# First FFN input: modulation computed as per-feature columns on a pre-transposed, normalised x

A Trainium2 kernel in Tile, reviewed for correctness before it was run.

## The reference

~~~python
import math
import jax, jax.numpy as jnp
from jax import lax
import numpy as np
D_MODEL = 1024
BATCH = 1
SEQ = 256
DEPTH = 2
N_MIXERS = 2
N_LAYERS_A = (DEPTH + 1) // 2
N_LAYERS_B = DEPTH // 2
D_FF = 2752
FFN_HALF = 0.5
ROPE_THETA = 500000.0
ROT_FRAC = 4
Q_BLOCK = 128
EPS = 1e-6
N_MOD = 9
A_HEADS = 16
A_HEAD_DIM = 64
A_KV_DIM = 64
IDX_HEADS = 8
IDX_DIM = 64
TOPK_MAX = 256
A_Q = A_HEADS * A_HEAD_DIM
A_IN = A_Q + 2 * A_KV_DIM + IDX_HEADS * IDX_DIM + IDX_DIM + IDX_HEADS
B_HEADS = 8
B_HEAD_DIM = 64
B_V_DIM = 2 * B_HEAD_DIM
B_QK = 2 * B_HEADS * B_HEAD_DIM
B_IN = 2 * B_QK + B_HEADS * B_V_DIM
kernel_name = "hybrid_dsa_diffattn_macaron_adaln"
def rmsnorm(x, g):
    xf = x.astype(jnp.float32)
    y = xf * lax.rsqrt(jnp.mean(xf * xf, axis=-1, keepdims=True) + EPS)
    return (y * g.astype(jnp.float32)).astype(x.dtype)
def modulate(h, shift, scale):
    return h * (1.0 + scale[:, None, :]) + shift[:, None, :]
def swiglu(h, w_gate, w_up, w_down):
    return (jax.nn.silu(h @ w_gate) * (h @ w_up)) @ w_down
def rope_tables(positions, head_dim):
    rot = head_dim // ROT_FRAC
    inv = ROPE_THETA ** (-jnp.arange(0, rot, 2, dtype=jnp.float32) / rot)
    ang = positions.astype(jnp.float32)[..., None] * inv
    return jnp.cos(ang), jnp.sin(ang)
def apply_rope(x, cos, sin):
    half = cos.shape[-1]
    rot = 2 * half
    shp = cos.shape[:2] + (1,) * (x.ndim - 3) + (half,)
    cos = cos.reshape(shp)
    sin = sin.reshape(shp)
    x1 = x[..., :half].astype(jnp.float32)
    x2 = x[..., half:rot].astype(jnp.float32)
    xr = jnp.concatenate([x1 * cos - x2 * sin, x2 * cos + x1 * sin], axis=-1)
    return jnp.concatenate([xr.astype(x.dtype), x[..., rot:]], axis=-1)
def dsa_mixer(h, w_in, w_out, cos, sin):
    B, S, _ = h.shape
    top_k = min(TOPK_MAX, S // 4)
    proj = h @ w_in
    o1 = A_Q
    o2 = o1 + A_KV_DIM
    o3 = o2 + A_KV_DIM
    o4 = o3 + IDX_HEADS * IDX_DIM
    o5 = o4 + IDX_DIM
    q = apply_rope(proj[..., :o1].reshape(B, S, A_HEADS, A_HEAD_DIM), cos, sin)
    k = apply_rope(proj[..., o1:o2], cos, sin)
    v = proj[..., o2:o3]
    qi = apply_rope(proj[..., o3:o4].reshape(B, S, IDX_HEADS, IDX_DIM), cos, sin)
    ki = apply_rope(proj[..., o4:o5], cos, sin)
    wi = proj[..., o5:].astype(jnp.float32) * (IDX_HEADS ** -0.5 * IDX_DIM ** -0.5)
    ki32 = ki.astype(jnp.float32)
    key_pos = jnp.arange(S)
    scale = A_HEAD_DIM ** -0.5
    gather = jax.vmap(lambda arr, ids: arr[ids])
    def block(i):
        start = i * Q_BLOCK
        t = start + jnp.arange(Q_BLOCK)
        q_b = lax.dynamic_slice_in_dim(q, start, Q_BLOCK, axis=1)
        qi_b = lax.dynamic_slice_in_dim(qi, start, Q_BLOCK, axis=1)
        wi_b = lax.dynamic_slice_in_dim(wi, start, Q_BLOCK, axis=1)
        logits = jnp.einsum('bthd,bsd->bths', qi_b.astype(jnp.float32), ki32)
        score = jnp.einsum('bth,bths->bts', wi_b, jax.nn.relu(logits))
        causal = key_pos[None, :] <= t[:, None]
        score = jnp.where(causal[None], score, -jnp.inf)
        _, idx = lax.top_k(score, top_k)
        k_sel = gather(k, idx).astype(jnp.float32)
        v_sel = gather(v, idx).astype(jnp.float32)
        s = jnp.einsum('bthd,btkd->bhtk', q_b.astype(jnp.float32), k_sel) * scale
        valid = idx <= t[None, :, None]
        s = jnp.where(valid[:, None], s, -jnp.inf)
        p = jax.nn.softmax(s, axis=-1)
        o = jnp.einsum('bhtk,btkd->bthd', p, v_sel)
        return o.reshape(B, Q_BLOCK, A_HEADS * A_KV_DIM).astype(h.dtype)
    out = lax.map(block, jnp.arange(S // Q_BLOCK))
    out = jnp.transpose(out, (1, 0, 2, 3)).reshape(B, S, A_HEADS * A_KV_DIM)
    return out @ w_out
def diff_mixer(h, w_in, w_out, lam, subln_g, cos, sin, layer_idx):
    B, S, _ = h.shape
    lam_init = 0.8 - 0.6 * math.exp(-0.3 * layer_idx)
    proj = h @ w_in
    q = apply_rope(proj[..., :B_QK].reshape(B, S, 2, B_HEADS, B_HEAD_DIM), cos, sin)
    k = apply_rope(proj[..., B_QK:2 * B_QK].reshape(B, S, 2, B_HEADS, B_HEAD_DIM), cos, sin)
    v = proj[..., 2 * B_QK:].reshape(B, S, B_HEADS, B_V_DIM)
    lam32 = lam.astype(jnp.float32)
    lam_val = (jnp.exp(jnp.sum(lam32[0] * lam32[1])) - jnp.exp(jnp.sum(lam32[2] * lam32[3]))
               + lam_init)
    k32 = k.astype(jnp.float32)
    v32 = v.astype(jnp.float32)
    key_pos = jnp.arange(S)
    scale = B_HEAD_DIM ** -0.5
    def block(i):
        start = i * Q_BLOCK
        t = start + jnp.arange(Q_BLOCK)
        q_b = lax.dynamic_slice_in_dim(q, start, Q_BLOCK, axis=1).astype(jnp.float32)
        s = jnp.einsum('btchd,bschd->bchts', q_b, k32) * scale
        causal = key_pos[None, :] <= t[:, None]
        s = jnp.where(causal, s, -jnp.inf)
        p = jax.nn.softmax(s, axis=-1)
        a = p[:, 0] - lam_val * p[:, 1]
        o = jnp.einsum('bhts,bshe->bthe', a, v32)
        o = rmsnorm(o, subln_g) * (1.0 - lam_init)
        return o.reshape(B, Q_BLOCK, B_HEADS * B_V_DIM).astype(h.dtype)
    out = lax.map(block, jnp.arange(S // Q_BLOCK))
    out = jnp.transpose(out, (1, 0, 2, 3)).reshape(B, S, B_HEADS * B_V_DIM)
    return out @ w_out
def setup_inputs(seed: int = 0) -> dict:
    key = jax.random.key(seed)
    ks = jax.random.split(key, 18)
    f32 = jnp.float32
    def nrm(k, shape, fan_in, scale=1.0):
        return jax.random.normal(k, shape, f32) * (scale * fan_in ** -0.5)
    x = jax.random.normal(ks[0], (BATCH, SEQ, D_MODEL), f32)
    c = jax.random.normal(ks[1], (BATCH, D_MODEL), f32)
    offsets = jax.random.randint(ks[2], (BATCH, 1), 0, 1024, dtype=jnp.int32)
    positions = offsets + jnp.arange(SEQ, dtype=jnp.int32)[None, :]
    return {
        "x": x,
        "c": c,
        "positions": positions,
        "ada_w": nrm(ks[3], (DEPTH, D_MODEL, N_MOD * D_MODEL), D_MODEL, 0.5),
        "ada_b": 0.02 * jax.random.normal(ks[4], (DEPTH, N_MOD * D_MODEL), f32),
        "pre_norm": 1.0 + 0.05 * jax.random.normal(ks[5], (DEPTH, 3, D_MODEL), f32),
        "post_norm": 1.0 + 0.05 * jax.random.normal(ks[6], (DEPTH, 3, D_MODEL), f32),
        "ffn_w_gate": nrm(ks[7], (DEPTH, 2, D_MODEL, D_FF), D_MODEL),
        "ffn_w_up": nrm(ks[8], (DEPTH, 2, D_MODEL, D_FF), D_MODEL),
        "ffn_w_down": nrm(ks[9], (DEPTH, 2, D_FF, D_MODEL), D_FF),
        "dsa_w_in": nrm(ks[10], (N_LAYERS_A, D_MODEL, A_IN), D_MODEL),
        "dsa_w_out": nrm(ks[11], (N_LAYERS_A, A_HEADS * A_KV_DIM, D_MODEL), A_HEADS * A_KV_DIM),
        "diff_w_in": nrm(ks[12], (N_LAYERS_B, D_MODEL, B_IN), D_MODEL),
        "diff_w_out": nrm(ks[13], (N_LAYERS_B, B_HEADS * B_V_DIM, D_MODEL), B_HEADS * B_V_DIM),
        "diff_lambda": 0.1 * jax.random.normal(ks[14], (N_LAYERS_B, 4, B_HEAD_DIM), f32),
        "diff_subln": 1.0 + 0.05 * jax.random.normal(ks[15], (N_LAYERS_B, B_V_DIM), f32),
    }
def reference(x, c, positions, ada_w, ada_b, pre_norm, post_norm, ffn_w_gate, ffn_w_up,
              ffn_w_down, dsa_w_in, dsa_w_out, diff_w_in, diff_w_out, diff_lambda, diff_subln):
    cos, sin = rope_tables(positions, A_HEAD_DIM)
    cond = jax.nn.silu(c)
    for i in range(DEPTH):
        mod = cond @ ada_w[i] + ada_b[i]
        sh0, sc0, g0, sh1, sc1, g1, sh2, sc2, g2 = jnp.split(mod, N_MOD, axis=-1)
        h = modulate(rmsnorm(x, pre_norm[i, 0]), sh0, sc0)
        y = swiglu(h, ffn_w_gate[i, 0], ffn_w_up[i, 0], ffn_w_down[i, 0])
        x = x + FFN_HALF * g0[:, None, :] * rmsnorm(y, post_norm[i, 0])
        h = modulate(rmsnorm(x, pre_norm[i, 1]), sh1, sc1)
        j = i // N_MIXERS
        if i % N_MIXERS == 0:
            y = dsa_mixer(h, dsa_w_in[j], dsa_w_out[j], cos, sin)
        else:
            y = diff_mixer(h, diff_w_in[j], diff_w_out[j], diff_lambda[j], diff_subln[j],
                           cos, sin, i)
        x = x + g1[:, None, :] * rmsnorm(y, post_norm[i, 1])
        h = modulate(rmsnorm(x, pre_norm[i, 2]), sh2, sc2)
        y = swiglu(h, ffn_w_gate[i, 1], ffn_w_up[i, 1], ffn_w_down[i, 1])
        x = x + FFN_HALF * g2[:, None, :] * rmsnorm(y, post_norm[i, 2])
    return x
_drawn_inputs = setup_inputs
def setup_inputs(seed=0):
    import zlib
    import numpy as np
    out = dict(_drawn_inputs(seed))
    spreads = {}
    factors = {}
    for name, (base, spread) in spreads.items():
        noise = np.random.default_rng([zlib.crc32(name.encode()), seed]).standard_normal(out[name].shape)
        drawn = base * np.exp(spread * noise) if base else spread * noise
        out[name] = __import__('jax').numpy.asarray(drawn.astype(out[name].dtype))
    for name, factor in factors.items():
        out[name] = (out[name] * factor).astype(out[name].dtype)
    return out
~~~

## The kernel before

This version passed the check below.

Parts that the change does not touch are left out, as marked.

~~~python
import math
from contextlib import ExitStack
import concourse.bass as bass
import concourse.tile as tile
from concourse import mybir
from concourse._compat import with_exitstack
F32 = mybir.dt.float32
F32R = mybir.dt.float32r
I32 = mybir.dt.int32
AF = mybir.ActivationFunctionType
OP = mybir.AluOpType
AX = mybir.AxisListType
PSUM = bass.MemoryType.PSUM
D = 1024
DFF = 2752
EPS = 1e-6
EPS_COL = 0.032
INV_FREQ = [500000.0 ** (-i / 16.0) for i in range(0, 16, 2)]
NEG = -1e30
LAM_INIT = 0.8 - 0.6 * math.exp(-0.3 * 1)
HALF = 480
JOINT = [[960, 512], [1472, 512], [1984, 512], [2496, 256]]
LAG = 5
WBUFS = 7
RAWBUFS = 5
URGENT = 300
LAGX = 2
LAGN = 3
FDEL = [1, 3]
SETUP = [54, 60]
APRI = 0
TPRI = [200, 200]
BGSTART = [29, 2, 0, 0, 0, 4]
BGEND = [2, 2, 6, 5, 6, 0]
PEJ = [3, 2, 2, 3]
PIECES = [(i * 256, 256) for i in range(4)]
BIGBUFS = 11
MODBUFS = 5
BGCUM = [20, 24, 40, 55, 60, 64]
def bcast_rows(ap, n):
    return bass.AP(tensor=ap.tensor, offset=ap.offset, ap=[[0, 128], [1, n]])
@with_exitstack
def trunk(ctx, tc, x, c, positions, ada_w, ada_b, pre_norm, post_norm, ffn_w_gate, ffn_w_up,
          ffn_w_down, dsa_w_in, dsa_w_out, diff_w_in, diff_w_out, diff_lambda, diff_subln, out):
    nc = tc.nc
    consts = ctx.enter_context(tc.tile_pool(name="consts", bufs=1))
    wpool = ctx.enter_context(tc.tile_pool(name="wpool", bufs=WBUFS))
    rawp = ctx.enter_context(tc.tile_pool(name="rawp", bufs=RAWBUFS))
    actp = ctx.enter_context(tc.tile_pool(name="actp", bufs=1))
    tmpp = ctx.enter_context(tc.tile_pool(name="tmpp", bufs=4))
    small = ctx.enter_context(tc.tile_pool(name="small", bufs=2))
    psum = ctx.enter_context(tc.tile_pool(name="psum", bufs=1, space=PSUM))
    def urgent():
        return tc.high_priority(offset=URGENT)
    def tmp(name, shape=(128, 1024), dt=F32):
        return tmpp.tile(list(shape), dt, name=name, tag="tmp")
    def big(name, shape, dt=F32):
        return actp.tile(list(shape), dt, name=name, tag="big", bufs=BIGBUFS)
    def acc_tile(name):
        return psum.tile([128, 2, 512], F32, name=name, tag="acc", bufs=2)
    def tr_tile(name):
        return psum.tile([128, 4, 128], F32, name=name, tag="tr", bufs=2)
    def s_tile(name):
        return psum.tile([128, 4, 128], F32, name=name, tag="sc", bufs=2)
    def half(hf):
        return slice(hf * 512, (hf + 1) * 512)
    def flat(t):
        return t.rearrange("p a b -> p (a b)")
    HT = consts.tile([128, 2, 2, 8, 128], F32R, name="HT")
    crow = consts.tile([128, 8], F32, name="crow")
    nc.sync.dma_start(crow, c.rearrange("o (p j) -> (o p) j", j=8))
    X = []
    for t in range(2):
        xt = consts.tile([128, D + 2], F32, name=f"x{t}")
        nc.vector.memset(xt[:, D:D + 2], EPS_COL)
        X.append(xt)
    epsc = consts.tile([128, 1], F32, name="epsc")
    nc.vector.memset(epsc, EPS)
    jp = tmp("jp", (128, 128), I32)
    nc.gpsimd.iota(jp, pattern=[[1, 128]], base=0, channel_multiplier=-1)
    ident = consts.tile([128, 128], F32, name="ident")
    nc.vector.tensor_scalar(ident, jp, 0.0, None, op0=OP.is_equal)
    negc = consts.tile([128, 256], F32, name="negc")
    nc.vector.memset(negc[:, 0:128], 0.0)
    nc.vector.tensor_scalar(negc[:, 128:256], jp, 0.0, -NEG, op0=OP.is_gt, op1=OP.mult)
    ones = consts.tile([128, 128], F32, name="ones")
    nc.vector.memset(ones, 1.0)
    onesr = consts.tile([128, 128], F32R, name="onesr")
    nc.vector.tensor_copy(onesr, ones)
    mhalf = consts.tile([128, 8], F32, name="mhalf")
    nc.vector.memset(mhalf, -0.5)
    scond = consts.tile([128, 8], F32, name="scond")
    nc.scalar.activation(scond, crow, AF.Silu)
    cos2 = consts.tile([128, 2, 16], F32, name="cos2")
    sin2 = consts.tile([128, 2, 16], F32, name="sin2")
    lamneg = consts.tile([128, 1], F32, name="lamneg")
    sublnc = consts.tile([128, 1], F32, name="sublnc")
    def setup_rope():
        pi = small.tile([128, 2], I32, name="pi", bufs=1)
        nc.sync.dma_start(pi, positions.rearrange("o (t p) -> p (o t)", p=128))
        pf = small.tile([128, 2], F32, name="pf", bufs=1)
        nc.vector.tensor_copy(pf, pi)
        invf = small.tile([128, 8], F32, name="invf", bufs=1)
        for i in range(8):
            nc.vector.memset(invf[:, i:i + 1], INV_FREQ[i])
        ang = small.tile([128, 2, 8], F32, name="ang", bufs=1)
        for t in range(2):
            nc.vector.tensor_scalar(ang[:, t, :], invf, pf[:, t:t + 1], None, op0=OP.mult)
        kk = small.tile([128, 2, 8], F32, name="kk", bufs=1)
        magic = 12582912.0
        nc.vector.tensor_scalar(kk, ang, 1.0 / (2 * math.pi), magic, op0=OP.mult, op1=OP.add)
        nc.vector.tensor_scalar(kk, kk, magic, None, op0=OP.subtract)
        c1 = 6.28125
        c2 = math.floor((2 * math.pi - c1) * 2 ** 19) / 2 ** 19
        c3 = 2 * math.pi - c1 - c2
        for cc in (c1, c2, c3):
            nc.vector.scalar_tensor_tensor(ang, kk, -cc, ang, op0=OP.mult, op1=OP.add)
        nc.vector.tensor_scalar(ang, ang, math.pi, -math.pi, op0=OP.min, op1=OP.max)
        an = small.tile([128, 2, 8], F32, name="an", bufs=1)
        nc.vector.tensor_scalar(an, ang, -1.0, None, op0=OP.mult)
        nc.vector.tensor_tensor(an, an, ang, op=OP.max)
        nc.vector.tensor_scalar(an, an, -1.0, math.pi / 2, op0=OP.mult, op1=OP.add)
        nc.scalar.activation(sin2[:, :, 8:16], ang, AF.Sin)
        nc.scalar.activation(cos2[:, :, 0:8], an, AF.Sin)
        nc.vector.tensor_copy(cos2[:, :, 8:16], cos2[:, :, 0:8])
        nc.vector.tensor_scalar(sin2[:, :, 0:8], sin2[:, :, 8:16], -1.0, None, op0=OP.mult)
    def setup_diff():
        lb = small.tile([128, 4, 64], F32, name="lb", bufs=1)
        nc.sync.dma_start(lb.rearrange("p a b -> p (a b)"), bcast_rows(diff_lambda, 256))
        pr = small.tile([128, 2, 64], F32, name="lpr", bufs=1)
        nc.vector.tensor_tensor(pr, lb[:, 0:4:2, :], lb[:, 1:4:2, :], op=OP.mult)
        sm = small.tile([128, 2], F32, name="lsm", bufs=1)
        nc.vector.tensor_reduce(sm, pr, AX.X, OP.add)
        nc.scalar.activation(sm, sm, AF.Exp)
        nc.vector.tensor_tensor(lamneg, sm[:, 1:2], sm[:, 0:1], op=OP.subtract)
        nc.vector.tensor_scalar(lamneg, lamneg, -LAM_INIT, None, op0=OP.add)
        nc.sync.dma_start(sublnc, diff_subln.rearrange("o d -> d o"))
        nc.vector.tensor_scalar(sublnc, sublnc, 1.0 - LAM_INIT, None, op0=OP.mult)
    blocks = []
    block_of = []
    def add_matrix(w, k_tot, c0, n, r0=0):
        for k0 in range(0, k_tot, 256):
            rows = min(256, k_tot - k0)
            for j in range((rows + 127) // 128):
                block_of.append((len(blocks), j))
            blocks.append((w, r0 + k0, rows, c0, n, False))
    def add_joint(w, c0, n):
        rows = 128 * 1024 // n
        for k0 in range(0, D, rows):
            block_of.append((len(blocks), 0))
            blocks.append((w, k0, rows, c0, n, True))
    def add_ffn(l, s):
        gate, up, down = ffn_w_gate[l, s], ffn_w_up[l, s], ffn_w_down[l, s]
        if (l, s) == (0, 0):
            for k0 in range(0, D, 256):
                b = len(blocks)
                block_of.extend([(b, 0), (b + 1, 0), (b, 1), (b + 1, 1)])
                blocks.append((gate, k0, 256, 0, 2 * HALF, False))
                blocks.append((up, k0, 256, 0, HALF, False))
            add_matrix(up, D, HALF, HALF)
        else:
# ... lines 162 to 179 left out
    W = {}
    def halves_of(raw, hl):
        nc.scalar.copy(hl[0], raw)
        nc.vector.tensor_tensor(hl[1], raw, hl[0].bitcast(F32), op=OP.subtract)
    def make_block(b):
        w, k0, rows, c0, n, joint = blocks[b]
        src = w[k0:k0 + rows, c0:c0 + n]
        if joint:
            raw = rawp.tile([128, rows // 128, n], F32, name="raw", tag="raw")
            nc.sync.dma_start(raw, src.rearrange("(j p) n -> p j n", p=128))
            hl = wpool.tile([128, 2, rows // 128, n], F32R, name="wj", tag="whl")
            halves_of(raw, (hl[:, 0], hl[:, 1]))
            return [hl]
        raw = rawp.tile([128, 2, 1024], F32, name="raw", tag="raw")
        full = rows // 128
        rest = rows - full * 128
        nc.sync.dma_start(raw[:, 0:full, 0:n], src[0:full * 128].rearrange("(j p) n -> p j n", p=128))
        if rest:
            for p in (0, 64):
                nc.sync.dma_start(raw[p:p + 64, full, 0:n], src[full * 128:rows])
        made = []
        for j in range(full + (1 if rest else 0)):
            r = 128 if j < full else rest
            hl = wpool.tile([128, 2, 1024], F32R, name="whl", tag="whl")
            nc.scalar.copy(hl[:, 0, 0:n], raw[:, j, 0:n])
            nc.vector.tensor_tensor(hl[0:r, 1, 0:n], raw[0:r, j, 0:n], hl[0:r, 0, 0:n].bitcast(F32), op=OP.subtract)
            made.append(hl)
        return made
    def weight(i):
        b, j = block_of[i]
        if b not in W:
            W[b] = make_block(b)
        return W[b][j]
    pos = [0, 0]
    def mm(t, acc, a_hl, k, halves, first, last, rows=128):
        w = weight(pos[t])
        pos[t] += 1
        hi = a_hl[0:rows, 0, k, :]
        lo = a_hl[:, 1, k, :]
        seq = []
        if rows == 128:
            steps = ((hi, 0, 128), (hi, 1, 128), (lo, 0, 128))
        else:
            steps = ((a_hl[:, 0, k, :], 0, 128), (hi, 1, rows))
        for lhs, part, r in steps:
            c0 = 0
            for hf, n in enumerate(halves):
                seq.append((hf, lhs, w[0:r, part, c0:c0 + n], n))
                c0 += n
        if last:
            seq.sort(key=lambda m: m[0])
        seen = set()
        for i, (hf, lhs, rhs, n) in enumerate(seq):
            nc.tensor.matmul(acc[:, hf, 0:n], lhs, rhs, start=(first and hf not in seen),
                             stop=(last and i % 3 == 2))
            seen.add(hf)
    def mm_joint(acc, k0, n, first, last):
        w = weight(pos[0])
        pos[0] += 1
# ... lines 239 to 242 left out
        for j in range(kt):
            for b in range(nb):
                for i, (wp, hp) in enumerate(((0, 0), (0, 1), (1, 0))):
                    nc.tensor.matmul(a[:, b, :], w[:, wp, j, b * 128:(b + 1) * 128], HT[:, :, hp, k0 + j, :],
                                     start=(first and j == 0 and i == 0 and b % 2 == 0),
                                     stop=(last and j == kt - 1 and i == 2), skip_group_check=True)
    MOD = {}
    def mod_tile(n, name):
        MOD.setdefault(n, {})[name] = t = consts.tile([128, D], F32, name=name, tag="mod", bufs=MODBUFS)
        return t
    def ada_items(n, part):
        l, s = divmod(n, 3)
        c0 = (3 * s + part) * D
        box = {}
        def begin():
            box["a"] = a = mod_tile(n, ("sh", "g", "pg")[part])
            nc.gpsimd.memset(a, 0.0)
            nc.sync.dma_start(a[0:1, :], ada_b[l:l + 1, c0:c0 + 1024])
        def go(i):
            raw = rawp.tile([128, 2, 1024], F32, name="araw", tag="raw")
            nc.sync.dma_start(raw, ada_w[l, :, c0:c0 + 1024].rearrange("(p j) n -> p j n", j=8)[:, 2 * i:2 * i + 2, :])
            a = box["a"]
            with tc.high_priority(offset=APRI):
                for j in range(2):
                    nc.vector.scalar_tensor_tensor(a, raw[:, j, :], scond[:, 2 * i + j:2 * i + j + 1], a,
                                                   op0=OP.mult, op1=OP.add)
        def end():
            a = box["a"]
            hl = rawp.tile([128, 2, 1024], F32R, name="ahl", tag="raw")
            if part:
                pb = tmp("pnb")
                nc.sync.dma_start(pb, bcast_rows((post_norm if part == 2 else pre_norm)[l, s], D))
            nc.scalar.copy(hl[:, 0, :], a)
            nc.vector.tensor_tensor(hl[:, 1, :], a, hl[:, 0, :].bitcast(F32), op=OP.subtract)
            m = a
            for hf in range(2):
                sl = half(hf)
                ps = tr_tile("ps_m")
                nc.tensor.matmul(flat(ps), onesr, hl[:, 0, sl], start=True, stop=False)
                nc.tensor.matmul(flat(ps), onesr, hl[:, 1, sl], start=False, stop=True)
                if part == 0:
                    nc.scalar.copy(m[:, sl], flat(ps))
                elif part == 1:
                    nc.vector.scalar_tensor_tensor(m[:, sl], flat(ps), 1.0, pb[:, sl], op0=OP.add, op1=OP.mult)
                else:
                    nc.vector.scalar_tensor_tensor(m[:, sl], flat(ps), 1.0 if s == 1 else 0.5, pb[:, sl],
                                                   op0=OP.mult, op1=OP.mult)
        def item(i):
            if i == 0:
                begin()
            go(i)
            if i == 3:
                end()
        return [lambda i=i: item(i) for i in range(4)]
    def first_part(q):
        f0, n = PIECES[q]
        c = slice(f0, f0 + n)
        m = MOD[0]
        if q == 0:
            m["rows"] = big("abrow", (4, 2, 256))
            nc.sync.dma_start(m["rows"], ada_b[0:1, 0:2048].rearrange("o (a q n) -> (o q) a n", a=2, n=256))
            mod_tile(0, "g")
            mod_tile(0, "sh")
            m["pn"] = big("pnb0", (128, 1024))
        raws = []
        for i in range(4):
            raw = big("fraw", (128, 2, 2, n))
            src = ada_w[0, :, 0:2048].rearrange("(p j) (a n) -> p j a n", j=8, a=2)
            for part in range(2):
                nc.sync.dma_start(raw[:, :, part, :], src[:, 2 * i:2 * i + 2, part, c])
            raws.append(raw)
        if f0 % 512 == 0:
            nc.sync.dma_start(m["pn"][:, f0:f0 + 512], bcast_rows(pre_norm[0, 0, f0:f0 + 512], 512))
        pn = m["pn"][:, c]
        a = tmp("facc", (128, 2, n))
        ps = flat(tr_tile("ps_mod0"))[:, 0:2 * n]
        r = f0 // 256
        nc.tensor.matmul(ps, ident[0:4, r:r + 1].to_broadcast([4, 128]),
                         m["rows"][:, :, f0 % 256:f0 % 256 + n], start=True, stop=False)
        for j in range(8):
            rj = raws[j // 2][:, j % 2]
            sj = scond[:, j:j + 1]
            if j == 0:
                nc.vector.tensor_scalar(a, rj, sj, None, op0=OP.mult)
            elif j >= 8 - PEJ[q]:
                nc.tensor.matmul(ps, sj.to_broadcast([128, 128]), flat(rj), start=False, stop=False)
            else:
                nc.vector.scalar_tensor_tensor(a, rj, sj, a, op0=OP.mult, op1=OP.add)
        nc.tensor.matmul(ps, ones, flat(a), start=False, stop=True)
        nc.vector.scalar_tensor_tensor(m["g"][:, c], ps[:, n:2 * n], 1.0, pn, op0=OP.add, op1=OP.mult)
        nc.scalar.copy(m["sh"][:, c], ps[:, 0:n])
    def rstd_of(ss, n, name):
        r = small.tile([128, 8], F32, name=name, tag="rstd", bufs=4)
        nc.vector.tensor_scalar(r[:, 0:n], ss, EPS, None, op0=OP.add)
        nc.gpsimd.tensor_tensor(r[:, 0:n], r[:, 0:n], mhalf[:, 0:n], op=OP.pow)
        return r
    def split(dst, part, src, rows=128):
        nc.scalar.copy(dst[0:rows, 0, part, :], src)
        nc.vector.tensor_tensor(dst[0:rows, 1, part, :], src, dst[0:rows, 0, part, :].bitcast(F32),
                                op=OP.subtract)
    def normed(t):
        xt = X[t]
        ss = small.tile([128, 2], F32, name="ss", tag="ss", bufs=4)
        r = small.tile([128, 1], F32, name="rstd", tag="rstd1", bufs=4)
        for hf, w in enumerate((512, 513)):
            junk = tmp("junk", (128, 513))
            nc.scalar.activation(junk[:, 0:w], xt[:, hf * 512:hf * 512 + w], AF.Square, scale=1.0 / 32,
                                 accum_out=ss[:, hf:hf + 1])
        nc.scalar.activation(r, ss[:, 0:1], AF.Identity, bias=ss[:, 1:2])
        nc.gpsimd.tensor_tensor(r, r, mhalf[:, 0:1], op=OP.pow)
        return r, HT[:, t]
    def modulated(n, t, r, hT, k0, m):
        c = slice(k0 * 128, (k0 + m) * 128)
        h = tmp("h", (128, m * 128))
        nc.vector.tensor_tensor(h, X[t][:, c], MOD[n]["g"][:, c], op=OP.mult)
        nc.vector.scalar_tensor_tensor(h, h, r, MOD[n]["sh"][:, c], op0=OP.mult, op1=OP.add)
        ps = tr_tile("ps_x")
        for j in range(m):
            nc.tensor.transpose(ps[:, j, :], h[:, j * 128:(j + 1) * 128], ident)
        split(hT, slice(k0, k0 + m), ps[:, 0:m, :])
    FIRST = {}
    def first_h(t, k):
        for q, (f0, n) in enumerate(PIECES):
            if f0 == k * 128 and q not in FIRST:
                FIRST[q] = True
                first_part(q)
                if q == 0:
                    FIRST["x"] = []
                    for u in range(2):
                        nc.sync.dma_start(X[u][:, 0:D], x[0, u * 128:(u + 1) * 128, :])
                        FIRST["x"].append(normed(u))
                for u in range(2):
                    modulated(0, u, *FIRST["x"][u], k, n // 128)
        return FIRST["x"][t][1]
    def prenorm(t, n):
        r, hT = normed(t)
        for q in range(2):
            modulated(n, t, r, hT, 4 * q, 4)
        return hT
    def transposed(hT, src, q, scale=None):
        ps = tr_tile("ps_a")
        for j in range(4):
            k = 4 * q + j
            nc.tensor.transpose(ps[:, j, :], src[:, k * 128:(k + 1) * 128], ident)
        if scale is None:
            split(hT, slice(4 * q, 4 * q + 4), ps)
        else:
            c = slice(4 * q, 4 * q + 4)
            nc.scalar.activation(hT[:, 0, c, :], ps, AF.Copy, scale=scale)
            nc.vector.scalar_tensor_tensor(hT[:, 1, c, :], ps, scale, hT[:, 0, c, :].bitcast(F32),
                                           op0=OP.mult, op1=OP.subtract)
    def postnorm(t, y, n, last=False):
        ss = small.tile([128, 2], F32, name="ssy", tag="ssy", bufs=4)
        r = small.tile([128, 1], F32, name="rstdy", tag="rstd1", bufs=4)
        u = tmp("u")
        for hf in range(2):
            junk = tmp("junk", (128, 513))
            nc.scalar.activation(junk[:, 0:512], y[:, hf, :], AF.Square, scale=1.0 / 32, accum_out=ss[:, hf:hf + 1])
            if hf == 0:
                nc.scalar.activation(ss[:, 0:1], ss[:, 0:1], AF.Identity, bias=epsc)
        nc.scalar.activation(r, ss[:, 0:1], AF.Identity, bias=ss[:, 1:2])
        nc.gpsimd.tensor_tensor(r, r, mhalf[:, 0:1], op=OP.pow)
        for hf in range(2):
            nc.vector.tensor_tensor(u[:, half(hf)], y[:, hf, :], MOD[n]["pg"][:, half(hf)], op=OP.mult)
        for hf in range(2):
            h = half(hf)
            nc.vector.scalar_tensor_tensor(X[t][:, h], u[:, h], r, X[t][:, h], op0=OP.mult, op1=OP.add)
            if last:
                nc.sync.dma_start(out[0, t * 128:(t + 1) * 128, h], X[t][:, h])
    def matmuls(t, acc, a_hl, halves, k_tiles=8):
        for k in range(k_tiles):
            yield
            mm(t, acc, a_hl, k, halves, k == 0, k == k_tiles - 1)
    JOINED = {}
    def ffn(t, n):
        acts = []
        def gated(act_f, w):
            nb = (w + 127) // 128
            aT = big("ffa", (128, 2, 4, 128), F32R)
            ps = tr_tile("ps_act")
            full = w // 128
            for j in range(nb):
                nc.tensor.transpose(ps[:, j, :], act_f[:, j * 128:j * 128 + 128], ident)
            nc.scalar.copy(aT[:, 0, 0:nb, :], ps[:, 0:nb, :])
            nc.vector.tensor_tensor(aT[:, 1, 0:full, :], ps[:, 0:full, :], aT[:, 0, 0:full, :].bitcast(F32),
                                    op=OP.subtract)
            if full < nb:
                nc.vector.tensor_tensor(aT[64:128, 0, full, :], ps[64:128, full, :],
                                        aT[64:128, 0, full, :].bitcast(F32), op=OP.subtract)
            for j in range(nb):
                acts.append((aT[:, :, j:j + 1, :], min(128, w - j * 128)))
        if n:
            with urgent():
                hT = prenorm(t, n)
            ga = acc_tile("gate")
            yield from matmuls(t, ga, hT, (HALF, HALF))
            sg = tmp("sg", (128, 2, HALF))
            nc.scalar.activation(sg, ga[:, :, 0:HALF], AF.Silu)
            up = acc_tile("up")
            yield from matmuls(t, up, hT, (HALF, HALF))
            af = tmp("act")
            act = af[:, 0:2 * HALF].rearrange("p (a b) -> p a b", a=2)
            nc.vector.tensor_tensor(act, up[:, :, 0:HALF], sg, op=OP.mult)
        else:
            ga = acc_tile("gate")
            ua = s_tile("upA").rearrange("p (o a) b -> p o (a b)", o=1)
            for k in range(8):
# ... lines 450 to 453 left out
                mm(t, ua, hT, k, (HALF,), k == 0, k == 7)
            sg = tmp("sg", (128, 2, HALF))
            af = tmp("act")
            act = af[:, 0:2 * HALF].rearrange("p (a b) -> p a b", a=2)
            for hf in range(2):
# ... lines 459 to 466 left out
        if t == 0:
            while n not in JOINED:
                yield "wait"
            acts.extend((a[:, :, :, 0:128], 128) for a in JOINED[n])
        else:
            both = []
            for c0, w in JOINT:
                nb = w // 128
                for name in ("gate", "up"):
                    acc = acc_tile(name)
                    for k0 in range(0, 8, 1024 // w):
                        yield
                        mm_joint(acc, k0, w, k0 == 0, k0 + 1024 // w == 8)
                    av = acc.rearrange("p a (b m) -> p (a b) m", m=256)[:, 0:nb, :]
                    if name == "gate":
                        sg = tmp("sgj", (128, nb, 256))
                        nc.scalar.activation(sg, av, AF.Silu)
                act = tmp("actj", (128, nb, 256))
                for b in range(0, nb, 2):
                    nc.vector.tensor_tensor(act[:, b:b + 2, :], av[:, b:b + 2, :], sg[:, b:b + 2, :], op=OP.mult)
                    aT = big("ffj", (128, 2, 2, 256), F32R)
                    split(aT, slice(0, 2), act[:, b:b + 2, :])
                    both.extend([aT[:, :, 0:1, :], aT[:, :, 1:2, :]])
            JOINED[n] = both
            acts.extend((a[:, :, :, 128:256], 128) for a in both)
        y = acc_tile("ydown")
        for k, (a, rows) in enumerate(acts):
            yield
            mm(t, y, a, 0, (512, 512), k == 0, k == len(acts) - 1, rows=rows)
        with urgent():
            postnorm(t, y, n, last=(n == 5))
    def rope(v, g, t):
        ab = tmp("rab", (128, 2, 16, 16))
        a, b = ab[:, 0], ab[:, 1]
        cs = cos2[:, t, None, :].to_broadcast([128, g, 16])
        s0 = sin2[:, t, None, 0:8].to_broadcast([128, g, 8])
        s1 = sin2[:, t, None, 8:16].to_broadcast([128, g, 8])
        nc.vector.tensor_tensor(a[:, 0:g, :], v[:, :, 0:16], cs, op=OP.mult)
        nc.vector.tensor_tensor(b[:, 0:g, 0:8], v[:, :, 8:16], s0, op=OP.mult)
        nc.vector.tensor_tensor(b[:, 0:g, 8:16], v[:, :, 0:8], s1, op=OP.mult)
        nc.vector.tensor_tensor(v[:, :, 0:16], a[:, 0:g, :], b[:, 0:g, :], op=OP.add)
    SH = {}
    def blocks_T(src, n, dst=None, hl=None):
        for q in range(0, n, 4):
            m = min(4, n - q)
            ps = tr_tile("ps_b")
            for j in range(m):
                nc.tensor.transpose(ps[:, j, :], src[:, (q + j) * 128:(q + j + 1) * 128], ident)
            if dst is not None:
                nc.scalar.copy(dst(q, m), ps[:, 0:m, :])
            if hl is not None:
                nc.scalar.copy(hl(0, q, m), ps[:, 0:m, :])
                nc.vector.tensor_tensor(hl(1, q, m), ps[:, 0:m, :], hl(0, q, m).bitcast(F32), op=OP.subtract)
    def product(out, lhs, rhs):
        if not isinstance(lhs, tuple):
            nc.tensor.matmul(out, lhs, rhs, start=True, stop=True)
            return
        for i, (a, b) in enumerate(((0, 0), (0, 1), (1, 0))):
            nc.tensor.matmul(out, lhs[a], rhs[b], start=(i == 0), stop=(i == 2), skip_group_check=True)
    def softmax(P, nk, S, negmask, mn, sums, h0):
        for i, si in enumerate(S):
            nc.vector.tensor_tensor_reduce(P[:, i, 0:nk], si, negmask, 1.0, 3.4e38, OP.add, OP.min,
                                           mn[:, h0 + i:h0 + i + 1])
        for i in range(len(S)):
# ... lines 531 to 537 left out
    def dsa(t, n):
        with urgent():
# ... lines 540 to 543 left out
            if t == 0:
                SH["kk"] = small.tile([128, 2, 128], F32, name="kk32", bufs=1)
                SH["kkhl"] = big("kkhl", (128, 2, 2, 256), F32R)
                SH["v"] = small.tile([128, 2, 64], F32, name="vdsa", bufs=1)
            kk, kkhl, v = SH["kk"], SH["kkhl"], SH["v"]
        pa = acc_tile("projA")
        yield from matmuls(t, pa, hT, (384, 328))
        with urgent():
            A = tmp("pA", (128, 712))
            nc.scalar.copy(A[:, 0:384], pa[:, 0, 0:384])
            nc.scalar.copy(A[:, 384:712], pa[:, 1, 0:328])
            rope(A[:, 128:704].rearrange("p (g d) -> p g d", d=64), 9, t)
            rope(A[:, 0:64].rearrange("p (g d) -> p g d", d=64), 1, t)
            kd = tmp("kd", (128, 2, 2, 64))
            nc.vector.tensor_copy(kd[:, 0], A[:, None, 0:64].to_broadcast([128, 2, 64]))
            nc.vector.tensor_copy(kd[:, 1], A[:, None, 640:704].to_broadcast([128, 2, 64]))
            wi = small.tile([128, 8], F32, name="wi")
            nc.vector.tensor_scalar(wi, A[:, 704:712], 8 ** -0.5 * 64 ** -0.5, None, op0=OP.mult)
            nc.vector.tensor_copy(v[:, t, :], A[:, 64:128])
            kdf = kd.rearrange("p a b d -> p (a b d)")
            sw = big("score", (128, 3, 256))
            score, work, negbias = sw[:, 0, 0:nk], sw[:, 1, 0:nk], sw[:, 2, 0:nk]
            if t == 0:
                qiT = big("qi32", (128, 4, 128))
                qT = big("q32", (128, 8, 128))
                blocks_T(A[:, 128:640], 4, dst=lambda i, m: qiT[:, i:i + m, :])
                blocks_T(kdf, 2, dst=lambda i, m: kk[:, i:i + m, :], hl=lambda p, i, m: kkhl[:, p, i:i + m, keys])
            else:
                qiT = [big("qihl", (128, 2, 4, 128), F32R)]
                qT = [big("qhl", (128, 2, 4, 128), F32R) for _ in range(2)]
                blocks_T(A[:, 128:640], 4, hl=lambda p, i, m: qiT[0][:, p, i:i + m, :])
                blocks_T(kdf, 2, hl=lambda p, i, m: kkhl[:, p, i:i + m, keys])
# ... lines 576 to 585 left out
            for g in range(0, 16, 2 * per):
                for par in range(2):
                    groups.append([g + par + 2 * j for j in range(per)])
            box = {}
            def logits(gi):
                S = flat(s_tile("dsaL"))
                for j, i in enumerate(groups[gi]):
                    qk(S[:, j * nk:(j + 1) * nk], qiT, 1, i)
                rl = big("relu", (128, 512))
                nc.scalar.activation(rl, S, AF.Relu)
                box[gi] = rl
            def score_up(gi):
                for j, i in enumerate(groups[gi]):
                    nc.vector.scalar_tensor_tensor(score, box[gi][:, j * nk:(j + 1) * nk], wi[:, i:i + 1],
                                                   score if i else negc[:, 256 - nk:256],
                                                   op0=OP.mult, op1=OP.add if i else OP.subtract)
            pipelined(2 * nb, [logits, score_up])
        with tc.high_priority(offset=TPRI[t]):
            m8 = small.tile([128, 8], F32, name="m8")
# ... lines 605 to 609 left out
            nc.vector.tensor_scalar(negbias, work, -2e38, -NEG, op0=OP.is_gt, op1=OP.mult)
            nc.vector.tensor_tensor(negbias, negbias, negc[:, 256 - nk:256], op=OP.add)
        qa = acc_tile("projQ")
        yield from matmuls(t, qa, hT, (512, 512))
        with urgent():
            q = tmp("q")
            for hf in range(2):
                nc.scalar.activation(q[:, half(hf)], qa[:, hf, :], AF.Copy, scale=-0.125)
# ... lines 618 to 622 left out
            O = acc_tile("dsaO")
            sums = small.tile([128, 16], F32, name="sums")
            mn = small.tile([128, 16], F32, name="mn")
            upg = per // 2
            sb, pb, ptb = {}, {}, {}
            def heads_of(u):
                return groups[u // upg][2 * (u % upg):2 * (u % upg) + 2]
            def scores(u):
                g = u // upg
                if u % upg == 0:
                    sb[g] = flat(s_tile("dsaS"))
                    for j, h in enumerate(groups[g]):
                        qk(sb[g][:, j * nk:(j + 1) * nk], qT, 0, h)
            def soft(u):
                PP = big("PP", (128, 2, 512))
                P = PP[:, 0].rearrange("p (a b) -> p a b", b=256)
# ... lines 639 to 642 left out
            def turn(u):
                ps = tr_tile("ps_p")
                for i in range(2):
                    for b in range(nb):
                        nc.tensor.transpose(ps[:, i * nb + b, :], pb[u][0][:, i, b * 128:(b + 1) * 128], ident)
                PT = pb[u][1]
                nc.scalar.copy(PT[:, 0:2 * nb, :], ps[:, 0:2 * nb, :])
                ptb[u] = PT
            def values(u):
                for i, h in enumerate(heads_of(u)):
                    for b in range(nb):
                        nc.tensor.matmul(flat(O)[:, h * 64:(h + 1) * 64], ptb[u][:, i * nb + b, :], v[:, b, :],
                                         start=(b == 0), stop=(b == nb - 1), skip_group_check=True)
            rs = small.tile([128, 16], F32, name="rsd")
            o = tmp("o")
            oT = HT[:, t]
            def finish(u):
# ... lines 660 to 675 left out
    def diff(t, n):
# ... lines 677 to 696 left out
        with urgent():
# ... lines 698 to 713 left out
            mn = small.tile([128, 16], F32, name="mn")
            sums = small.tile([128, 16], F32, name="sums")
            rs = small.tile([128, 16], F32, name="rsd")
            ss = small.tile([128, 8], F32, name="sso")
# ... lines 718 to 730 left out
            def soft(u):
                h = order[u]
                P = big("Pd", (128, 2, 256))
                S = sb[u // per]
# ... lines 735 to 738 left out
            def blend(u):
                h = order[u]
                P = pb[u]
# ... lines 742 to 747 left out
            PT = [big("PTd", (128, 8, 128)) for _ in range(nb)]
# ... lines 749 to 761 left out
        with urgent():
# ... lines 763 to 765 left out
            O = acc_tile("diffO")
# ... lines 767 to 776 left out
            def finish(u):
# ... lines 778 to 781 left out
                e = small.tile([128, 4], F32, name="epss")
# ... lines 783 to 798 left out
    SUB = [ffn, dsa, ffn, ffn, diff, ffn]
    FSTEP = 16 + 2 * sum(8 * w // 1024 for _, w in JOINT) + (2 * HALF + 127) // 128 + (DFF - 2 * HALF) // 128
    NSTEP = [FSTEP + 8, 24, FSTEP, FSTEP, 32, FSTEP]
    ENDS = [sum(NSTEP[:n + 1]) for n in range(6)]
    bg = []
    made = [0]
    CUM = [0] + BGCUM
# ... lines 806 to 829 left out
    def lag():
        left = min(e - pos[0] for e in ENDS if e >= pos[0])
        return LAG + (LAGX if left < LAGN else 0)
    waits = False
    while alive[0] or alive[1]:
        t = 0 if alive[0] and not waits and (pos[0] - pos[1] < lag() or not alive[1]) else 1
        waits = False
        if alive[t]:
            try:
# ... lines 839 to 842 left out
_INS = ['x', 'c', 'positions', 'ada_w', 'ada_b', 'pre_norm', 'post_norm', 'ffn_w_gate', 'ffn_w_up',
        'ffn_w_down', 'dsa_w_in', 'dsa_w_out', 'diff_w_in', 'diff_w_out', 'diff_lambda', 'diff_subln']
def kernel(**inputs):
# ... lines 846 to 850 left out
    for name in _INS:
        a = _np.ascontiguousarray(inputs[name])
        arrays[f"in_{name}_dram"] = a
        args.append(nc.dram_tensor(f"in_{name}_dram", a.shape, mybir.dt.from_np(a.dtype), kind="ExternalInput").ap())
    args.append(nc.dram_tensor("out_0_dram", (1, 256, 1024), F32, kind="ExternalOutput").ap())
# ... lines 856 to 860 left out
~~~

## The change

The first sublayer's shift and scale are now produced as columns, one value per feature partition, by one-column matmuls whose stationary operand is the raw or the weighted ada_w block. Each 128-feature block is then finished by one `tensor_scalar` with two per-partition scalars and split straight into `HT` for both token tiles. The first pieces shrink to 128 features so that the first matmul can start earlier, and the broadcast rows and per-piece transposes go away.

~~~diff
--- before.py
+++ after.py
@@ -31,10 +31,10 @@
 APRI = 0
 TPRI = [200, 200]
 BGSTART = [29, 2, 0, 0, 0, 4]
 BGEND = [2, 2, 6, 5, 6, 0]
-PEJ = [3, 2, 2, 3]
-PIECES = [(i * 256, 256) for i in range(4)]
+PIECES = [(0, 128), (128, 128), (256, 256), (512, 256), (768, 256)]
+PEROWS = [(7,), (7,), (3, 7), (3, 7), (3, 7)]
 BIGBUFS = 11
 MODBUFS = 5
 BGCUM = [20, 24, 40, 55, 60, 64]
 def bcast_rows(ap, n):
@@ -295,43 +295,51 @@
                 end()
         return [lambda i=i: item(i) for i in range(4)]
     def first_part(q):
         f0, n = PIECES[q]
+        m = n // 128
         c = slice(f0, f0 + n)
-        m = MOD[0]
-        if q == 0:
-            m["rows"] = big("abrow", (4, 2, 256))
-            nc.sync.dma_start(m["rows"], ada_b[0:1, 0:2048].rearrange("o (a q n) -> (o q) a n", a=2, n=256))
-            mod_tile(0, "g")
-            mod_tile(0, "sh")
-            m["pn"] = big("pnb0", (128, 1024))
         raws = []
         for i in range(4):
             raw = big("fraw", (128, 2, 2, n))
             src = ada_w[0, :, 0:2048].rearrange("(p j) (a n) -> p j a n", j=8, a=2)
             for part in range(2):
                 nc.sync.dma_start(raw[:, :, part, :], src[:, 2 * i:2 * i + 2, part, c])
             raws.append(raw)
-        if f0 % 512 == 0:
-            nc.sync.dma_start(m["pn"][:, f0:f0 + 512], bcast_rows(pre_norm[0, 0, f0:f0 + 512], 512))
-        pn = m["pn"][:, c]
         a = tmp("facc", (128, 2, n))
-        ps = flat(tr_tile("ps_mod0"))[:, 0:2 * n]
-        r = f0 // 256
-        nc.tensor.matmul(ps, ident[0:4, r:r + 1].to_broadcast([4, 128]),
-                         m["rows"][:, :, f0 % 256:f0 % 256 + n], start=True, stop=False)
+        ps = flat(tr_tile("ps_mod0"))[:, 0:2 * m]
+        begun = False
+        def column_sums(block, by, stop=False):
+            nonlocal begun
+            for part in range(2):
+                for k in range(m):
+                    o = part * m + k
+                    nc.tensor.matmul(ps[:, o:o + 1], block[:, part, k * 128:(k + 1) * 128], by, start=not begun,
+                                     stop=stop, skip_group_check=True)
+                    begun = True
+        first = True
         for j in range(8):
             rj = raws[j // 2][:, j % 2]
             sj = scond[:, j:j + 1]
-            if j == 0:
+            if j in PEROWS[q]:
+                column_sums(rj, sj)
+            elif first:
                 nc.vector.tensor_scalar(a, rj, sj, None, op0=OP.mult)
-            elif j >= 8 - PEJ[q]:
-                nc.tensor.matmul(ps, sj.to_broadcast([128, 128]), flat(rj), start=False, stop=False)
+                first = False
             else:
                 nc.vector.scalar_tensor_tensor(a, rj, sj, a, op0=OP.mult, op1=OP.add)
-        nc.tensor.matmul(ps, ones, flat(a), start=False, stop=True)
-        nc.vector.scalar_tensor_tensor(m["g"][:, c], ps[:, n:2 * n], 1.0, pn, op0=OP.add, op1=OP.mult)
-        nc.scalar.copy(m["sh"][:, c], ps[:, 0:n])
+        column_sums(a, ones[:, 0:1], stop=True)
+        k0 = f0 // 128
+        mc = small.tile([128, 2, m], F32, name="modc")
+        nc.vector.tensor_tensor(mc, ps.rearrange("p (a k) -> p a k", a=2), fcol[:, 0:2, k0:k0 + m], op=OP.add)
+        nc.vector.tensor_tensor(mc[:, 1], mc[:, 1], fcol[:, 2, k0:k0 + m], op=OP.mult)
+        h = tmp("h", (128, m, 2, 128))
+        for k in range(m):
+            nc.vector.tensor_scalar(h[:, k], FIRST["xT"][(k0 + k) // 4][:, (k0 + k) % 4], mc[:, 1, k:k + 1],
+                                    mc[:, 0, k:k + 1], op0=OP.mult, op1=OP.add)
+            hi, lo = HT[:, :, 0, k0 + k, :], HT[:, :, 1, k0 + k, :]
+            nc.scalar.copy(hi, h[:, k])
+            nc.vector.tensor_tensor(lo, h[:, k], hi.bitcast(F32), op=OP.subtract)
     def rstd_of(ss, n, name):
         r = small.tile([128, 8], F32, name=name, tag="rstd", bufs=4)
         nc.vector.tensor_scalar(r[:, 0:n], ss, EPS, None, op0=OP.add)
         nc.gpsimd.tensor_tensor(r[:, 0:n], r[:, 0:n], mhalf[:, 0:n], op=OP.pow)
@@ -360,21 +368,37 @@
         for j in range(m):
             nc.tensor.transpose(ps[:, j, :], h[:, j * 128:(j + 1) * 128], ident)
         split(hT, slice(k0, k0 + m), ps[:, 0:m, :])
     FIRST = {}
+    fcol = consts.tile([128, 3, 8], F32, name="fcol")
+    def first_x():
+        for u in range(2):
+            nc.sync.dma_start(X[u][:, 0:D], x[0, u * 128:(u + 1) * 128, :])
+        rows = big("frows", (24, 128))
+        nc.sync.dma_start(rows[0:16, :], ada_b[0:1, 0:2048].rearrange("o (r n) -> (o r) n", n=128))
+        nc.sync.dma_start(rows[16:24, :], pre_norm[0, 0:1, :].rearrange("o (r n) -> (o r) n", n=128))
+        FIRST["xT"] = xT = [big("xT", (128, 4, 2, 128)) for _ in range(2)]
+        ps = flat(tr_tile("ps_f"))
+        nc.tensor.transpose(ps[:, 0:24], rows, ident[0:24, 0:24])
+        nc.vector.tensor_copy(fcol.rearrange("p a k -> p (a k)"), ps[:, 0:24])
+        nc.vector.tensor_scalar(fcol[:, 1], fcol[:, 1], 1.0, None, op0=OP.add)
+        for u in range(2):
+            r, _ = normed(u)
+            xr = tmp("xr")
+            nc.vector.tensor_scalar(xr, X[u][:, 0:D], r, None, op0=OP.mult)
+            for q in range(2):
+                ps = tr_tile("ps_x")
+                for j in range(4):
+                    nc.tensor.transpose(ps[:, j, :], xr[:, (4 * q + j) * 128:(4 * q + j + 1) * 128], ident)
+                nc.scalar.copy(xT[q][:, :, u, :], ps)
     def first_h(t, k):
+        if not FIRST:
+            first_x()
         for q, (f0, n) in enumerate(PIECES):
             if f0 == k * 128 and q not in FIRST:
                 FIRST[q] = True
                 first_part(q)
-                if q == 0:
-                    FIRST["x"] = []
-                    for u in range(2):
-                        nc.sync.dma_start(X[u][:, 0:D], x[0, u * 128:(u + 1) * 128, :])
-                        FIRST["x"].append(normed(u))
-                for u in range(2):
-                    modulated(0, u, *FIRST["x"][u], k, n // 128)
-        return FIRST["x"][t][1]
+        return HT[:, t]
     def prenorm(t, n):
         r, hT = normed(t)
         for q in range(2):
             modulated(n, t, r, hT, 4 * q, 4)
~~~

## The check

The check is the build for the chip, then a run in the instruction-level simulator with its race detector on. The run must end, and the outputs must be finite and agree with the reference within bounds. The ways it can end:

A. it passes
B. a data race: two accesses to the same memory (SBUF, PSUM or DRAM) that nothing orders, a PSUM bank conflict among them
C. a semaphore race: a wait that different increments can meet, or an increment or clear that is not ordered with a wait and can change what the wait sees
D. deadlock or hang: instructions wait on each other for ever, whether the build finds the cycle, the simulator stops, or the run times out
E. NaN or inf turns up in an output or on the way
F. wrong values: finite, but they differ from the reference by more than the check allows
G. a read of memory that was never written or still holds another tile's data, or an access out of bounds
H. the build refuses the kernel: no space, an operand or instruction that the hardware rules do not allow, or a check of the builder such as low-precision accumulation
I. the chip stops the program with an error

## The review, before the run

**PSUM accumulation in `column_sums` (least trusted place).** Up to four columns of one `tr` bank accumulate at once, but only the first matmul has `start=not begun`.
- By the Trainium skill's PSUM page, that start clears the written-bits of the whole 2 KiB bank over the quadrants written. M is 128, so all four quadrants are covered.
- The other columns' first matmuls find clear bits and overwrite. Later matmuls add.
- The columns are disjoint and no second start hits the bank. `begun` is local to each piece, so every new `ps_mod0` starts afresh.
- Parts 0 and 1 of `raw` arrive by separate DMAs, so part 1 might be ready first. Same-bank accesses within a tile are serialised, so the start matmul stays first.
- `mm_joint` already relies on the same form (`b % 2 == 0` with `skip_group_check=True`).
- DVE reads `ps` only after all the writes. No second engine reads this bank.

**Layout of the sums.** `raw` holds row p*8+j on partition p, as `crow` does. The matmul gives, for each feature, the sum over p of block times `by`, in column `part*m+k`. `ps.rearrange("p (a k) -> p a k", a=2)` matches that. Each j goes either to PE or to DVE, never both. The first DVE row (j=0) initialises `a`.

**Bias columns.** `rows` is 24x128: 16 rows of ada_b (shift, then scale) and 8 of pre_norm. The transpose uses K=24 with `ident[0:24, 0:24]` and writes [128, 24]. Viewed as `(a k)`, that is shift, scale and norm. 1.0 is added to `fcol[:, 1]` only. So `mc[:, 1]` = (1+scale)·g and `mc[:, 0]` = shift.

**xT and HT indices.** `xT[q][:, :, u, :]` takes a [128,4,128] PSUM tile. The reader uses `[(k0+k)//4][:, (k0+k)%4]`, which is [128,2,128] over u. `HT[:, :, 0, k0+k, :]` is the same shape, with hi at index 0 and lo at index 1, as `split` and `mm` expect. Both halves and both u are written before any piece reads them.

**Piece coverage.** Starts 0, 128, 256, 512, 768 trigger at k=0, 1, 2, 4, 6 and cover all eight blocks. Each block is ready by its use. `first_h` still returns `HT[:, t]`.

**Slots.**
- `big`: one `frows`, two `xT`, then four `fraw` per piece. 3+4+4 = 11 exactly fills `BIGBUFS`. Piece 2 needs `frows` and piece 0 to be released, and neither depends on piece 2. `xT` is free after piece 4, before the FFN activations.
- `tmp`: junk, `xr`, `facc` and `h` are each consumed before the ring of four must return.
- `tr`: `ps_f`, four `ps_x`, then `ps_mod0`. Every one drains without needing a later tile.
- `mod` loses two early tiles, which only relaxes it.

**SBUF space.** Counting the visible tiles with 32-byte padding gives about 212,416 bytes per partition before. `fcol` adds 96 and two `modc` add 64, giving about 212,576 against about 208 KiB. It is tight but fits. `xT` is 4096 bytes, the existing `big` size.

**Operands.** The new matmuls are plain F32 with N=1. No PSUM operand goes to GpSimd or DMA. The one PSUM-reading `tensor_tensor` has its other input in SBUF. `hi` is written as F32R by ScalarE and `lo` by DVE, as before.

**Races.** Tile derives the waits. `ps_x` is read by ScalarE alone and `ps_f` by DVE alone. `HT` is written with the strided view that `mm_joint` already reads.

**Numerics.** (x·r)·((1+s)·g)+b is a reordering in fp32. A near-tie in the later top-k could flip, but the change is of rounding size.

**Names.** `FIRST` and `fcol` are closures bound before the first call. `if not FIRST` runs `first_x` once. `MOD[0]["pg"]` still comes through `setdefault`.

Chances: A 89%, B 1%, C 0.5%, D 2.5%, E 0.5%, F 2.5%, G 1%, H 2.5%, I 0.5%.

Forecast: A

## The result

The version passed the check. It also gave the right result on a Trainium2 chip.

## Why

The check passed and the chip gave the right result, so the question is which lines carry the risk.

**Several sums in one bank.** `ps` holds `2 * m` columns: two in a 128-feature piece, four in a 256-feature piece.
- A 128-feature piece makes two `column_sums` calls, one for j=7 and one for `a`, which is 4 matmuls. A 256-feature piece makes three calls, for j=3, j=7 and `a`, which is 12 matmuls.
- Only the first matmul of a piece has `start=not begun` true, because `begun = True` follows it at once. That start clears the written-bits of the whole bank. Every other column's first write then finds a clear bit and overwrites, and later writes add.
- The accesses to one bank of one tile are kept in code order, so a late DMA for one part cannot move another column ahead of the start.
- The slip nearby is a start on the first matmul of each column. By the Trainium skill's PSUM page a second start clears the first column's bit. In a 256-feature piece, columns 0 to 2 would then lose the share of j=3. In a 128-feature piece, column 0 would lose the share of j=7. The numbers would be finite and wrong (not run).

**Which index is which.** `raw` comes from `"(p j) (a n) -> p j a n"`, so row p*8+j sits on partition p, as in `crow` and `scond`. The column is `o = part * m + k`, and the reader views `ps` as `"p (a k) -> p a k"`. `fcol` has the same order: 16 rows of `ada_b`, shift before scale, then 8 rows of `pre_norm`. Writing `o = k * m + part` would leave the 128-feature pieces right, since m is 1, and swap two columns in the 256-feature pieces (not run).

**The 1.0 of the scale.** `fcol[:, 1]` gets 1.0 once, in `first_x`, before any piece reads it. `mc[:, 1]` is then multiplied by `fcol[:, 2]`. That gives (1+scale)·g, and `mc[:, 0]` stays the shift. Moving that `tensor_scalar` on `fcol[:, 1]` into `first_part` would add 1.0 to all eight columns again in every piece (not run).

**Scalars read right after they are made.** `mc` is written by VectorE and read by VectorE as two [128, 1] scalars in the next `tensor_scalar`. The engine alone does not make that safe, but the framework tracks the dependency and emits the wait.

**Slots.** `big` takes `frows`, two `xT` and four `fraw` per piece, so pieces 0 and 1 bring it to 1+2+4+4 = 11, which is `BIGBUFS`.
- In code order `frows` and `xT` are first written in `first_x`, before the first `fraw`.
- The four `fraw` of piece 2 therefore need slots that `frows`, piece 0 or piece 1 give back; `frows` and piece 0 alone give five. `frows` ends with its transpose. Piece 0's blocks end with its own matmuls and VectorE sums. Neither needs anything from piece 2.
- `xT[0]` stays until piece 2 and `xT[1]` until piece 4, and even with both held the remaining nine slots exceed the four that one piece needs.

**HT.** `hi` and `lo` are written for both token tiles at block `k0 + k`, the layout that `split` wrote before. The pieces start at blocks 0, 1, 2, 4 and 6 and cover all eight. `first_h` returns `HT[:, t]`, the tile that the old code returned.

**Not settled.** No run with any of these lines altered is shown, so the named slips are reasoning. The call site of `first_h` is left out, as are lines that may allocate further tiles. The fit in SBUF is shown by the build, not by the visible count. How much margin the reordered rounding leaves before the top-k selection is not shown.

## On a chip

The simulator pass leaves open whether real PSUM, whose bits an earlier kernel may have left set, treats the single start in each bank the same way; the skill's PSUM page says a mistake there gives wrong numbers with no error. The Trainium2 run gave the right result, which closes this for what was run. That the near-ties in the top-k survive the chip's rounding on other inputs rests on nothing shown.

## The review in hindsight

The forecast was right. The deciding step was the one on PSUM: "The other columns' first matmuls find clear bits and overwrite. Later matmuls add." It was tied to `start=not begun`, to the disjoint columns and to the same-bank ordering, and so closed the place most likely to give wrong values.

The layout step was also sound, because it matched the writer's `part*m+k` to the reader's `"p (a k) -> p a k"`.

There are two real weaknesses. "`tmp`: junk, `xr`, `facc` and `h` are each consumed before the ring of four must return" is stated without a count. The `big` bullet gives the order and the total of 11, but "Piece 2 needs `frows` and piece 0 to be released" asks for more than is needed: any four of the nine slots that `xT` does not hold are enough. Neither changed the outcome.

## What to carry to other kernels

When a change packs several accumulating columns whose sums are open at once into one PSUM bank, check that exactly one matmul per bank and quadrant group starts the sums (or, on trn2, that the region is memset to 0 first and no matmul starts), that it comes first, and that the columns are disjoint. When row results become columns, write out the producer's column number and the reader's view side by side, and test them with a size above one, since a size of one hides a swapped order. When a pool tag is filled to its last slot, list the tiles in order of first write and check that enough of the earlier ones can be released without the tiles that wait for their slots.
